# A change to a kernel

A Trainium2 kernel in Tile. Each change is traced through the code before it is run; then its result is given, and at the end why.

## The inputs

From the reference program:

~~~python
D_MODEL = 1024
BATCH = 1
SEQ = 1024
DEPTH = 1
GLA_HEADS = 4
GLA_DK = D_MODEL // 2
GLA_DV = D_MODEL
GLA_HK = GLA_DK // GLA_HEADS
GLA_HV = GLA_DV // GLA_HEADS
GLA_RANK = 16
GLA_TAU = 16.0
GLA_CHUNK = 64
SB_HEADS = 8
SB_WIDTH = D_MODEL
SB_HD = SB_WIDTH // SB_HEADS
SB_BLOCK = 128
N_BRANCH = 2
EPS = 1e-6
SPLIT_SIZES = [GLA_DK, GLA_DK, GLA_DV, GLA_DV, GLA_RANK,
               SB_WIDTH, SB_WIDTH, SB_WIDTH, SB_WIDTH, N_BRANCH * D_MODEL]
SPLIT_IDX = [int(v) for v in np.cumsum(SPLIT_SIZES)[:-1]]
IN_COLS = int(sum(SPLIT_SIZES))
kernel_name = "gla_stickbreaking_gated_hybrid"
_drawn_inputs = setup_inputs
def setup_inputs(seed: int = 0) -> dict:
    key = jax.random.key(seed)
    ks = jax.random.split(key, 12)
    f = jnp.float32
    x = jax.random.normal(ks[0], (BATCH, SEQ, D_MODEL), f)
    norm_g = 1.0 + 0.02 * jax.random.normal(ks[1], (D_MODEL,), f)
    w_in = jax.random.normal(ks[2], (D_MODEL, IN_COLS), f) * D_MODEL ** -0.5
    w_dec_up = jax.random.normal(ks[3], (GLA_RANK, GLA_DK), f) * GLA_RANK ** -0.5
    b_dec = 0.1 * jax.random.normal(ks[4], (GLA_DK,), f)
    gla_norm_g = 1.0 + 0.02 * jax.random.normal(ks[5], (GLA_HV,), f)
    w_pa = jax.random.normal(ks[6], (GLA_DV, D_MODEL), f) * GLA_DV ** -0.5
    w_pb = jax.random.normal(ks[7], (SB_WIDTH, D_MODEL), f) * SB_WIDTH ** -0.5
    b_gate = 0.01 * jax.random.normal(ks[8], (N_BRANCH * D_MODEL,), f)
    w_o = jax.random.normal(ks[9], (D_MODEL, D_MODEL), f) * D_MODEL ** -0.5
    final_g = 1.0 + 0.02 * jax.random.normal(ks[10], (D_MODEL,), f)
    return {"x": x, "norm_g": norm_g, "w_in": w_in, "w_dec_up": w_dec_up, "b_dec": b_dec,
            "gla_norm_g": gla_norm_g, "w_pa": w_pa, "w_pb": w_pb, "b_gate": b_gate,
            "w_o": w_o, "final_g": final_g}
def setup_inputs(seed=0):
    import zlib
    import numpy as np
    out = dict(_drawn_inputs(seed))
    spreads = {}
    factors = {'norm_g': 3.724, 'b_dec': 4.247, 'gla_norm_g': 23.771, 'b_gate': 27.805, 'final_g': 8.518}
    for name, (base, spread) in spreads.items():
        noise = np.random.default_rng([zlib.crc32(name.encode()), seed]).standard_normal(out[name].shape)
        drawn = base * np.exp(spread * noise) if base else spread * noise
        out[name] = __import__('jax').numpy.asarray(drawn.astype(out[name].dtype))
    for name, factor in factors.items():
        out[name] = (out[name] * factor).astype(out[name].dtype)
    return out
~~~

## The kernel

This version passes the check below. Parts that the changes do not touch are left out, as marked.

~~~python
import math
from contextlib import ExitStack
import concourse.bass as bass
import concourse.tile as tile
from concourse import mybir
from concourse._compat import with_exitstack
from concourse.masks import make_identity
F32 = mybir.dt.float32
F32R = mybir.dt.float32r
AF = mybir.ActivationFunctionType
ALU = mybir.AluOpType
PSUM = bass.MemoryType.PSUM
P = 128
T = 1024
D = 1024
KB = D // P
NT = T // P
HALF = 512
EPS = 1e-6
GLA_H = 4
SB_H = 8
DV = 256
CH = 64
NCH = T // CH
TAU = 16.0
RANK = 16
C_GQ, C_GK, C_GV, C_GG, C_GR = 0, 512, 1024, 2048, 3072
C_SQ, C_SK, C_SV, C_SG, C_MA, C_MB = 3088, 4112, 5136, 6160, 7184, 8208
# ... lines 29 to 35 stand in the diff
    def __init__(self, items):
        self.items = list(items)
    def run(self, n=None):
        while self.items and (n is None or n > 0 or not self.items[0][1]):
            f, unit = self.items.pop(0)
            f()
            if unit and n is not None:
                n -= 1
class Pairs:
    def __init__(self, jobs, late):
        self.jobs = [j() for j in jobs]
        self.late = late
        self.at = 0
        self.first = [j["load"] for j in self.jobs[:2]] + self.jobs[0]["split"][:3]
    def run(self, n=None, mid=(), post=()):
        while self.at < 7 * len(self.jobs) and (n is None or n > 0):
            i, u = divmod(self.at, 7)
            nxt = self.jobs[i + 1] if i + 1 < len(self.jobs) else None
            if u == 0:
                self.jobs[i]["split"][3]()
            elif nxt and u in (2, 4, 6):
                nxt["split"][u // 2 - 1]()
            if u == 1 and i + 2 < len(self.jobs):
                self.jobs[i + 2]["load"]()
            for fn, arg in mid:
                fn(arg)
            due = self.late.pop(0) if self.late else None
            self.jobs[i]["unit"](u)
            for fn, arg in post:
                fn(arg)
            if due:
                due()
            self.at += 1
            if n is not None:
                n -= 1
@with_exitstack
def hybrid_layer(ctx: ExitStack, tc: tile.TileContext, x, norm_g, w_in, w_up, b_dec,
                 gla_g, w_pa, w_pb, b_gate, w_o, final_g, out):
    nc = tc.nc
    x2 = x[0]
    o2 = out[0]
    inv_sqrt = 1.0 / math.sqrt(P)
    edge = ctx.enter_context(tc.tile_pool(name="edge", bufs=1, side="right"))
    edge.tile([P, EDGE // 4], F32, tag="edge", name="edge")
    const = ctx.enter_context(tc.tile_pool(name="const", bufs=1))
    dram = ctx.enter_context(tc.tile_pool(name="dram", bufs=1, space=bass.MemoryType.DRAM))
    ps = ctx.enter_context(tc.tile_pool(name="ps", bufs=2, space=PSUM))
    sw = ctx.enter_context(tc.tile_pool(name="sw", bufs=3, reuse_waits="tile"))
    ev = ctx.enter_context(tc.tile_pool(name="ev", bufs=5, reuse_waits="tile"))
# ... lines 85 to 102 left out
    d_s = {nm: dram_set("s" + nm, 2, [P, 2, HALF]) for nm in ("S3", "A22")}
# ... lines 104 to 126 left out
        return sw.tile([P, KB, DV], F32, tag="raw", name="raw", bufs=2)
    def w_tile(s):
        return sw.tile([P, KB, P], F32R, tag="w" + s, name="w" + s)
    def load_w(w, c0, eng=nc.vector, raw=None):
        raw = raw_tile()[:, :, 0:P] if raw is None else raw
# ... lines 132 to 136 left out
        raw = raw_tile()
# ... lines 138 to 170 left out
    def rstd_of(ssq, inv_n, r):
        nc.vector.tensor_scalar(r, ssq, inv_n, EPS, op0=ALU.mult, op1=ALU.add)
        nc.gpsimd.tensor_tensor(r, r, nhalf, op=ALU.pow)
    def pair_job(w, c0, evict, before=None):
# ... lines 175 to 179 left out
            tt = sw.tile([P, 4, 4, P], F32, tag="tt", name="tt", bufs=1)
# ... lines 181 to 196 left out
        splits = [lambda: two(("B11", "B21"), t["b"][:, :, 0]), lambda: two(("T2", "T1"), t["tt"][:, 0:2]),
                  b22, lambda: two(("T3", "T4"), t["tt"][:, 2:4])]
# ... lines 199 to 209 left out
        def unit(u):
            if before:
                before(u)
            if u == 0:
                product("x", "B11", "A11", first=True)
# ... lines 215 to 218 left out
            elif u == 2:
                product("x", "T2", "S2")
                keep("s2", "x")
            elif u == 3:
                product("z", "T1", "S1", first=True)
                keep("s5", "z")
            elif u == 4:
                product("x", "T3", "S3")
                evict(1, 1, t["x"], t["s5"])
            elif u == 5:
                product("z", "B22", "S4")
                evict(1, 0, t["z"], t["s2"])
            else:
                product("x", "T4", "A22")
# ... lines 233 to 240 left out
        return ev.tile([P, 2, HALF], F32R, tag="o", name="o", bufs=3)
# ... lines 242 to 252 left out
    def slot(i, shape, name, dt=F32):
# ... lines 254 to 259 left out
    comb = {"A11": hq[0, 0], "A12": hq[0, 1], "A22": hq[1, 1]}
# ... lines 261 to 263 left out
    vend = const.tile([P, SB_H, NT], F32, tag="vend", name="vend")
# ... lines 265 to 270 left out
    VPRODUCTS = [("A11", "B11"), ("A12", "B21"), ("A22", "T4"), ("S1", "T1"), ("S2", "T2"), ("S4", "B22"), ("S3", "T3")]
# ... lines 272 to 274 left out
            t = sw.tile([P, 4, 4, P], F32, tag="tt", name="vq", bufs=1).rearrange("p a b c -> p (a b c)")
# ... lines 276 to 290 left out
    def vq_sum(nm):
        x1, x2_, where = {"T1": ("B12", "B11", "B11"), "T2": ("B22", "T1", None), "T4": ("B21", "T2", "B21"),
                          "T3": ("B22", "B12", "B12")}[nm]
        dst = vq[where] if where else vq_tile(nm)
        nc.vector.tensor_sub(dst, vq[x1], vq[x2_])
        vq[nm] = dst
# ... lines 297 to 314 left out
    with tc.tile_pool(name="p0", bufs=3, reuse_waits="tile") as p0:
# ... lines 316 to 323 left out
        nc.sync.dma_start(gb, norm_g.partition_broadcast(P))
# ... lines 325 to 341 left out
        def norm_b(tb, g=None):
            out_, in_, gain = ((xss[tb], xts[tb], gb) if g is None else
                               (by_parity(a)[:, g] for a in (xss[tb], xts[tb], gb)))
            nc.vector.scalar_tensor_tensor(out_, in_, rs[tb], gain, op0=ALU.mult, op1=ALU.mult)
# ... lines 346 to 418 left out
    def qk_pair(c0, i, dst):
        def evict(J, n, bank, add):
# ... lines 421 to 423 left out
            nc.sync.dma_start(dst[2 * i + J][:, :, half(n)], o.bitcast(F32))
        return pair_job(w_in, c0 + i * DV, evict)
    def gqk_pair(c0, i, scale, d_e, dst):
        es = {}
        def before(u):
            if u in (0, 3, 4, 5):
                J, n = {0: (0, 0), 3: (1, 1), 4: (1, 0), 5: (0, 1)}[u]
                es[J, n] = ev.tile([P, HALF], F32, tag="f", name="f")
                nc.sync.dma_start(es[J, n], d_e[2 * i + J][:, half(n)])
        def evict(J, n, bank, add):
            h, e = 2 * i + J, es.pop((J, n))
            nc.vector.scalar_tensor_tensor(e, total(bank, add), scale, e, op0=ALU.mult, op1=ALU.mult)
            nc.sync.dma_start(dst[h][:, half(n)], e)
        return pair_job(w_in, c0 + i * DV, evict, before)
    def silu(v, dst):
        o = stage().bitcast(F32)
        nc.scalar.activation(o[:, 0], v, AF.Sigmoid)
        nc.vector.tensor_mul(o[:, 1], v, o[:, 0])
        nc.sync.dma_start(dst, o[:, 1])
    def gg_pair(h):
        return pair_job(w_in, C_GG + h * DV,
                        lambda J, n, bank, add: silu(total(bank, add), d_gg[h][:, J, half(n)]))
    def merge_pair(c0, i, dst):
        def evict(J, n, bank, add):
            if add is None:
                add = ev.tile([P, HALF], F32, tag="f", name="f")
                nc.scalar.activation(add, bank, AF.Copy)
            else:
                total(bank, add)
            nc.sync.dma_start(dst[2 * i + J][:, half(n)], add)
        return pair_job(w_in, c0 + i * DV, evict)
    def sg_pair(i):
        return pair_job(w_in, C_SG + i * DV,
                        lambda J, n, bank, add: silu(total(bank, add), d_sg[2 * i + J][:, half(n)]))
    def sv_pair(i):
        held = []
        def evict(J, n, bank, add):
            if add is None:
                add = ev.tile([P, HALF], F32, tag="f", name="f")
                nc.scalar.activation(add, bank, AF.Copy)
            else:
                total(bank, add)
            h = 2 * i + J
            nc.vector.tensor_copy(vend[:, h, 4 * n:4 * n + 4], add[:, P - 1:HALF:P])
            held.append((J, n, h, add))
            if (J, n) != (1, 1):
                while held:
                    diff(*held.pop())
# ... lines 472 to 481 stand in the diff
                    nc.tensor.transpose(pt[:, b * P:(b + 1) * P], d[:, b * P:(b + 1) * P], ident)
                o = stage()
                split(pt, o[:, 0], o[:, 1])
                for e in range(2):
                    nc.sync.dma_start(d_v[h][:, 4 * n:4 * n + 4, e],
                                      o[:, e].bitcast(F32).rearrange("p (b c) -> p b c", c=P))
            late.append(turn)
        return pair_job(w_in, C_SV + i * DV, evict)
    def gla_qk(i):
        return [gqk_pair(C_GQ, i, inv_sqrt, d_e1, d_gq), gqk_pair(C_GK, i, 1.0, d_e2, d_gk)]
    late = []
    pairs = Pairs([merge_pair(C_MA, i, d_ga) for i in range(3)] +
                  gla_qk(0) + [gg_pair(0), gg_pair(1)] + gla_qk(1) + [gg_pair(2), gg_pair(3)] +
                  [f for i in range(4) for f in (qk_pair(C_SQ, i, d_q), qk_pair(C_SK, i, d_k))] +
                  [sg_pair(i) for i in range(3)] + [merge_pair(C_MB, i, d_gb) for i in range(4)] +
                  [sv_pair(i) for i in range(4)] + [merge_pair(C_MA, 3, d_ga)], late)
    s1 = slot(6, [P, 4 * HALF], "s1").rearrange("p (t c) -> p t c", t=4)
    DEST = {"S1": (2, 4), "S2": (0, 1), "S4": (6, 7), "S3": (3, 5)}
    def h_sum(nm, t):
        a11, a12, a21, a22 = (wh[n, g, t] for n, g in ((0, 0), (0, 1), (1, 0), (1, 1)))
        if nm == "S1":
            nc.vector.tensor_add(a22, a21, a22)
        elif nm == "S2":
            nc.vector.tensor_sub(a22, a22, a11)
        elif nm == "S4":
            nc.vector.tensor_sub(a12, a12, a22)
        else:
            wh["S3", t] = ev.tile([P, HALF], F32, tag="f", name="f").rearrange("p (j c) -> p j c", c=P)
            nc.vector.tensor_sub(wh["S3", t], a11, a21)
    def h_split(nm, t):
        if nm not in comb:
            comb[nm] = tuple((a21b if i < 2 else sp).tile([P, 4, HALF], F32R, tag=SLOTS[i], name=nm, bufs=1)
                             for i in DEST[nm])
        src = {"S1": lambda: wh[1, 1, t], "S2": lambda: wh[1, 1, t], "S3": lambda: wh["S3", t],
               "S4": lambda: wh[0, 1, t]}[nm]()
        split(src, *(a[:, :, t * P:(t + 1) * P] for a in comb[nm]))
    def v_put(n, J, t, c):
        nc.sync.dma_start(d_gv[:, 4 * n + t, DV + J * VH:DV + (J + 1) * VH], c)
    vx = [ps.tile([P, HALF], F32, tag=tag, name="vx")[:, 0:VH] for tag in ("tr", "tr", "z", "z")]
    vy, keep4 = {}, {}
    def v_bank(u, t):
        if u in (0, 4, 6):
            return vx[t]
        if u != 5:
            vy[t] = (ps.tile([P, HALF], F32, tag="av", name="vy", bufs=1) if t == 3 else
                     ps.tile([P, HALF], F32, tag="pp", name="pp", bufs=3))[:, 0:VH]
        return vy[t]
    def v_item(u, jp, t, bank):
# ... lines 530 to 558 left out
    def stack(dst, src, rows):
        for r0, part in zip((0, 32, 64), rows):
            if part == "h":
                nc.scalar.activation(dst[r0:r0 + RANK], src, AF.Copy)
        r0 = 32 * rows.index("l")
        nc.vector.tensor_sub(dst[r0:r0 + RANK], src, dst[0:RANK].bitcast(F32))
# ... lines 565 to 568 left out
    def at(k, fn, *args):
        due[k].append((fn, args))
    for k, nm in ((0, "T1"), (1, "T2"), (6, "T4"), (17, "T3")):
# ... lines 572 to 575 left out
    for nm, ks, ls in (("S1", (3, 3, 4, 8), (10, 10, 15, 16)), ("S2", (19, 19, 20, 21), (23, 23, 24, 26)),
                       ("S4", (27, 27, 28, 29), (30, 30, 31, 32)), ("S3", (34, 34, 35, 36), (38, 38, 39, 40))):
# ... lines 578 to 585 left out
    for k, fn in zip((40, 46, 49, 53, 55), pairs.first):
        at(k, fn)
# ... lines 588 to 590 left out
    for k in range(60):
# ... lines 592 to 599 left out
        for fn, args in due[k]:
            fn(*args)
# ... lines 602 to 625 left out
    def decay_b(h):
        nc.scalar.activation(E[h], E[h], AF.Exp, scale=-1.0)
    def decay_c(h):
        nc.scalar.activation(E[h], E[h], AF.Ln, bias=1.0)
    def decay_d(h):
        nc.vector.scalar_tensor_tensor(E[h], U[h], 0.0, E[h], op0=ALU.min, op1=ALU.subtract)
    def decay_e(h):
        nc.vector.tensor_tensor_scan(U[h], rmask, E[h], 0.0, op0=ALU.mult, op1=ALU.add)
    def decay_f(h):
        nc.scalar.activation(E[h], U[h], AF.Exp, scale=1.0 / TAU)
        nc.scalar.activation(U[h], U[h], AF.Exp, scale=-1.0 / TAU)
# ... lines 637 to 642 left out
    for h, at, mids in ((0, (1, 2, 3, 4, 5, 5, 6, 7, 8), True), (2, (13, 14, 15, 16, 17, 16, 18, 21, 23), False)):
        for i, fn, h_ in ((0, logit, h), (1, logit, h + 1), (1, decay_a, h), (2, decay_b, h), (2, decay_a, h + 1),
                          (3, decay_b, h + 1), (3, decay_c, h), (4, decay_c, h + 1)):
            djobs[at[i]][0].append((fn, h_))
# ... lines 647 to 652 left out
    TSUMS = ((0, 1, 0), (1, 3, 1), (3, 3, 0), (2, 2, 3))
# ... lines 654 to 660 left out
    def tp_sum(j, i):
        dst, x1, x2_ = TSUMS[i]
        nc.vector.tensor_sub(tp[j][:, dst], tp[j][:, x1], tp[j][:, x2_])
# ... lines 664 to 673 left out
    for k, jobs in enumerate(djobs):
        pairs.run(1, *jobs)
        for fn, args in pjobs.get(k, ()):
            fn(*args)
# ... lines 678 to 693 left out
    def t_sum(k, i):
        dst, x1, x2_ = TSUMS[i]
        nc.vector.tensor_sub(wt[k][:, dst], wt[k][:, x1], wt[k][:, x2_])
    def t_store(k, i):
        nc.sync.dma_start((d_tp[:, 3] if k == 8 else d_t[k])[:, 2 * i:2 * i + 2], wt[k][:, 2 * i:2 * i + 2])
    tjobs = [[] for _ in range(GLA_AT - len(djobs))]
    for k in range(9):
        at = max(0, 4 * k - 1)
# ... lines 702 to 706 left out
    for jobs in tjobs:
        pairs.run(1)
        for fn, args in jobs:
            fn(*args)
# ... lines 711 to 723 left out
    def split2(src, shape, tag, bufs=2):
# ... lines 725 to 777 left out
    def mm3(dst, a, b, start=True, stop=True):
        nc.tensor.matmul(dst, a[0], b[0], start=start, stop=False)
        nc.tensor.matmul(dst, a[0], b[1], start=False, stop=False)
        nc.tensor.matmul(dst, a[1], b[0], start=False, stop=stop)
    def gl_out(h, b):
        t, st_ = gblk[h, b], gh[h]
        if b + 1 < NT:
            pu = ps.tile([P, HALF], F32, tag="z", name="pu")
            mm3(pu[:, 0:DV], t["kn"], t["v"])
        po = ps.tile([P, HALF], F32, tag="av", name="po", bufs=1)
        mm3(po[:, 0:DV], t["am"], t["v"], stop=b == 0)
        if b:
            mm3(po[:, 0:DV], t["qs"], st_["Ss"], start=False)
        if b == 0:
            S = st_["S"] = gv.tile([P, DV], F32, tag="S", name="S", bufs=1)
            nc.vector.tensor_copy(S, pu[:, 0:DV])
        elif b + 1 < NT:
            S = st_["S"]
            nc.vector.scalar_tensor_tensor(S, S, st_["fac"][:, 2, b, 0:1], pu[:, 0:DV],
                                           op0=ALU.mult, op1=ALU.add)
        if b + 1 < NT:
            st_["Ss"] = split2(S, [P, DV], "Ss", 1)
        on = t["on"] = gv.tile([P, DV], F32, tag="on", name="on", bufs=1)
        ssq = gv.tile([P, 1], F32, tag="ssq", name="ssq")
        nc.scalar.activation(on, po[:, 0:DV], AF.Square, accum_out=ssq)
        r = gv.tile([P, 1], F32, tag="r", name="r")
        rstd_of(ssq, 1.0 / DV, r)
        nc.vector.tensor_scalar(on, po[:, 0:DV], r, None, op0=ALU.mult)
    def gl_gate(h, b):
        t = gblk[h, b]
        pt = ps.tile([P, HALF], F32, tag="tr", name="tr")
        for j in range(2):
            js = slice(j * P, (j + 1) * P)
            nc.tensor.transpose(pt[:, js], t["on"][:, js], ident)
        for j in range(2):
            js = slice(j * P, (j + 1) * P)
            nc.vector.scalar_tensor_tensor(t["g"][:, j], pt[:, js], vcol[:, 20 + j:21 + j], t["g"][:, j],
                                           op0=ALU.mult, op1=ALU.mult)
        o = stage()[:, :, 0:DV].rearrange("p s (e c) -> p s e c", e=2)
        split(t["g"], o[:, 0], o[:, 1])
        for e in range(2):
            nc.sync.dma_start(d_ogl[e][:, :, h, b * P:(b + 1) * P], o[:, :, e].bitcast(F32))
        if b < 4:
            nc.sync.dma_start(d_g0[h][:, :, b * P:(b + 1) * P], t["g"])
    def gl_sum(h, b):
        if b < 4:
            return
        g, gp = (gblk[h, b][nm] for nm in ("g", "gp"))
# ... lines 826 to 832 stand in the diff
            return
        o = stage().rearrange("p e (s c) -> p e s c", c=P)
        for i, nm in enumerate(("g", "gp")):
            hi, lo = (o[:, e, 2 * i:2 * i + 2] for e in range(2))
            tc.keep_in_program_order(nc.scalar.activation(hi, t[nm], AF.Copy))
            tc.keep_in_program_order(nc.vector.tensor_sub(lo, t[nm], hi.bitcast(F32)))
        for e in range(2):
            nc.sync.dma_start(d_os[:, :, e, h, (b - 4) * P:(b - 3) * P], o[:, e].bitcast(F32))
    gl_half(0, 0)
    gl_load(*steps[0])
    pairs.run(4)
    gl_load(*steps[1])
    gl_local(*steps[0])
    pairs.run(2)
    for s, (h, b) in enumerate(steps):
        if s + 2 < len(steps):
            gl_load(*steps[s + 2])
        if b % 4 == 1 and s + 4 < len(steps):
            h2, b2 = steps[s + 4]
            gl_half(h2, b2 // 4)
        if s + 1 < len(steps):
            gl_local(*steps[s + 1])
        pairs.run(2)
        if s > 1:
            gl_sums_out(*steps[s - 2])
        gl_g(h, b)
        pairs.run(2)
        if s:
            gl_gate(*steps[s - 1])
        gl_out(h, b)
        if s:
            gl_sum(*steps[s - 1])
    pairs.run(3)
    gl_sums_out(*steps[-2])
    gl_gate(*steps[-1])
    gl_sum(*steps[-1])
    pairs.run(2)
    gl_sums_out(*steps[-1])
    gl_ctx.close()
    sl_ctx, sr_ctx = ExitStack(), ExitStack()
    sl = sl_ctx.enter_context(tc.tile_pool(name="sl", bufs=2, reuse_waits="tile"))
    qts, kts, vts = {}, {}, {}
    def load_head(h):
        kts[h] = sl.tile([P, 2, T], F32R, tag="k", name="k")
        nc.sync.dma_start(kts[h].bitcast(F32), d_k[h])
        vts[h] = [sl.tile([P, NT // 2, 2, P], F32R, tag="v", name="v", bufs=3) for _ in range(2)]
        for i, v in enumerate(vts[h]):
            nc.sync.dma_start(v.bitcast(F32), d_v[h][:, 4 * i:4 * i + 4])
# ... lines 881 to 906 left out
    near = [(sw.tile([P, 4 * HALF], F32R, tag="tt", name="ath", bufs=1),
             sw.tile([P, 4 * HALF], F32R, tag="raw", name="atl", bufs=2)),
            tuple(sb.tile([P, 13 * P], F32R, tag="at" + s, name="at" + s, bufs=1) for s in "hl")]
# ... lines 910 to 914 left out
    def scores(h, i):
# ... lines 916 to 918 left out
        om = bets[h, i] = sb.tile([P, T], F32, tag="be", name="be", bufs=4)
        npc = 1 if L <= HALF else 2
        w = L // npc
        for pc in reversed(range(npc)):
# ... lines 923 to 928 left out
            nc.scalar.activation(om[:, off + pc * w:off + (pc + 1) * w], zt[:, 0:w], AF.Sigmoid, scale=-inv_sqrt)
        rest = om[:, off:T][:, ::-1]
        nc.vector.tensor_tensor_scan(rest, rest, m1[:, off:T][:, ::-1], 1.0, op0=ALU.mult, op1=ALU.max)
    def turn(h, i):
        be = bets.pop((h, i))
        g, q = divmod(i, 4)
        L = (i + 1) * P
        def go(tag, keys, dst):
# ... lines 937 to 940 left out
            split(pt[:, 0:len(keys) * P].rearrange("p (a b) -> p a b", a=len(keys)), *dst)
# ... lines 942 to 944 left out
    def values(h, g):
# ... lines 946 to 960 left out
        for q in range(4):
            cs = slice(q * P, (q + 1) * P)
            nc.vector.scalar_tensor_tensor(gate[:, cs], pav[:, cs], vend[:, h, 4 * g + q:4 * g + q + 1], gate[:, cs],
                                           op0=ALU.add, op1=ALU.mult)
# ... lines 965 to 967 left out
        raw = raws[key] = raw_tile().rearrange("p a b -> p (a b)")[:, 0:2 * len(ns) * HALF].rearrange(
            "p (e t) -> p e t", e=2)
# ... lines 970 to 972 left out
        raw = raws.pop(key)
# ... lines 974 to 986 left out
    def unit(key, quads, n, fn):
        return (lambda: fn(proj_t(ws[key], quads, n)), True)
# ... lines 989 to 993 left out
    AO = {"A11": ("a11", 0, 0), "A12": ("a21", 1, 0), "A22": ("a21", 1, 1), "S1": ("a11", 1), "S2": ("a12", 2),
          "S3": ("a22", 0), "S4": ("a12", 3)}
# ... lines 996 to 1003 left out
    def wq_dma(nm, ii, raw):
        raw = raw.rearrange("p k c -> p (k c)").rearrange("p (j c) -> p j c", j=4)
        if nm[0] == "T":
            nc.sync.dma_start(raw, d_tp[:, :, ("T1", "T3", "T4", "T2").index(nm), ii * DV:(ii + 1) * DV])
# ... lines 1008 to 1018 left out
    def wload(nm, ii):
        def go():
            raw = wk.pop(0)
            wq_split(nm, ii, wq_dma(nm, ii, raw))
            wk.append(raw)
        return (go, False)
# ... lines 1025 to 1037 left out
        return ev.tile([P, HALF], F32, tag="f", name="f")
# ... lines 1039 to 1043 left out
            if J:
                nc.sync.dma_start(o[:, 1], d_u[i][:])
    def out_put(J, n, i, pt, add, gate_, res):
        eb = 2 * i + J
        tc.keep_in_program_order(nc.scalar.activation(gate_, gate_, AF.Sigmoid, bias=vcol[:, eb:eb + 1]))
        nc.vector.tensor_add(res, pt, add)
        nc.vector.tensor_mul(res, res, gate_)
        nc.sync.dma_start(d_ma[eb][:, half(n)], res)
    def pa_a(i):
        pt = pa_mm("A11", "B11", i)
        ps1[i] = f_tile()
        nc.scalar.activation(ps1[i], pt, AF.Copy)
        pt, u = pa_mm("S2", "T2", i), f_tile()
        nc.vector.tensor_add(u, pt, ps1[i])
        nc.sync.dma_start(d_u[i][:], u)
    def pa_b(i):
        out_load()
        o = og[0, 0, i]
        out_put(0, 0, i, pa_mm("A12", "B21", i), ps1.pop(i), o[:, 0], o[:, 1])
    def pa_c(i):
        out_load()
        o = og[1, 0, i]
        pt, w = pa_mm("S1", "T1", i), f_tile()
        nc.vector.tensor_add(w, pt, o[:, 1])
        nc.sync.dma_start(d_w[i][:], w)
        out_put(1, 0, i, pa_mm("S4", "B22", i), w, o[:, 0], o[:, 1])
    pd = {}
    def pd_load(i, Js=(1, 0)):
        def go():
            d = pd.setdefault(i, {})
            for J in Js:
                if J:
                    d["o"] = stage().bitcast(F32)
                nm, src = (("u", d_u), ("w", d_w))[J]
                d[nm] = (f_tile() if i != 2 else
                         sw.tile([P, 4, P], F32, tag="d" + "hl"[J], name="pd", bufs=1).rearrange("p a c -> p (a c)"))
                nc.sync.dma_start(d["o"][:, J], d_ga[2 * i + J][:, half(1)])
                nc.sync.dma_start(d[nm], src[i][:])
        return (go, False)
    def pa_d(i, J):
        d = pd[i]
        d["pt"] = pa_mm("S3", "T3", i) if J else pa_mm("A22", "T4", i, d["pt"])
        out_put(J, 1, i, d["pt"], d["wu"[1 - J]], d["o"][:, J], d["wu"[1 - J]])
    def unit_of(fn, *args):
        return (lambda: fn(*args), True)
    A, B, C = ([unit_of(fn, i) for i in range(4)] for fn in (pa_a, pa_b, pa_c))
    line = [gate_load(6), gate_load(7), gate(6, 0), gate(7, 0), o_dma("A11"), o_dma("S2"), gate(6, 1), wload("B11", 0),
            gate(7, 1), (out_load, False), wload("T2", 0), wload("B21", 0), o_dma("A12"),
# ... lines 1092 to 1099 stand in the diff
    st.run(2)
    scores(*steps[0])
    scores(*steps[1])
    for s, (h, i) in enumerate(steps):
        if i % 2 == 0 and s + 6 < len(steps):
            h2, i2 = steps[s + 6]
            load_q(h2, i2 // 2)
        if i == 3 and h + 1 < SB_H:
            load_head(h + 1)
        if s + 2 < len(steps):
            scores(*steps[s + 2])
        st.run(PA_PLAN.get((h, i), 0))
        turn(h, i)
        if i == 2 and h:
            values(h - 1, 1)
        elif i == 5:
            values(h, 0)
    values(SB_H - 1, 1)
    wk.clear()
    sl_ctx.close()
    sr_ctx.close()
    pq = ctx.enter_context(tc.tile_pool(name="pq", bufs=1, side="right", reuse_waits="tile"))
    px = ctx.enter_context(tc.tile_pool(name="px", bufs=1, side="right", reuse_waits="tile"))
    fg = pq.tile([P, D], F32, tag="fg", name="fg", bufs=1)
    ssq = pq.tile([P, NT, 2], F32, tag="ssq", name="ssq", bufs=1)
    mo_ctx = ExitStack()
    mo = mo_ctx.enter_context(tc.tile_pool(name="mo", bufs=1, reuse_waits="tile"))
    def place(i, nm):
        pool, tag = ((px, "x0"), (px, "x1"), (hp, "a11"), (hp, "a12"), (hp, "a22"), (a21b, "a21"))[i]
        return quarter(pool, nm, tag)
    def in_w():
        return [tuple(sw.tile([P, KB, P], F32R, tag=tag, name=tag).rearrange("p k c -> p (k c)")
                      .rearrange("p (j c) -> p j c", j=2) for tag in ("wh", "wl")) for _ in range(2)]
    oraw, op = {}, {}
    PLACES = {"bA11": 0, "bB11": 1, "bA12": 2, "bB21": 3, "bS2": 4, "bT2": 5, "bS1": 1, "bT1": 2, "bS3": 3,
              "bS4": 4, "bB22": 5, "bA22": 2, "bT4": 3,
              "A11": 0, "A12": 1, "B11": 4, "B21": 5, "T2": 2, "S2": 3, "T1": 4, "S1": 0, "B22": 5, "S4": 1, "T3": 2,
              "S3": 3, "A22": 0}
    WQ = {"B11": (0, 0), "B21": (1, 0), "B22": (1, 1)}
    def mo_tile(nm, j):
        return mo.tile([P, HALF], F32, tag=f"{nm}{j}", name=nm)
    def a_load(nm, js):
        n, e = int(nm[1]) - 1, int(nm[2]) - 1
        for j in js:
            oraw["b" + nm, j] = mo_tile(nm, j)
            last = nc.sync.dma_start(oraw["b" + nm, j], d_osb[2 * j + e][:, half(n)])
        return last.ins
# ... lines 1147 to 1153 stand in the diff
                eng.tensor_tensor(dst, oraw[pre + x1, j], oraw[pre + x2_, j], op=fn)
                oraw[pre + nm, j] = dst
    def o_load(nm, tag="raw"):
        raw = (raw_tile().rearrange("p k c -> p (k c)") if tag == "raw" else
               sw.tile([P, 4, 4, P], F32, tag="tt", name="tt", bufs=1).rearrange("p q a c -> p (q a c)"))
        oraw[nm] = raw = raw.rearrange("p (j c) -> p j c", j=4)
        b, core = nm[0] == "b", nm.lstrip("b")
        if core[0] == "T":
            for j in range(4):
                nc.sync.dma_start(raw[:, j], d_t[j + (0 if b else 4)][:, ("T1", "T3", "T4", "T2").index(core)])
        elif core in WQ:
            e, J = WQ[core]
            for j in range(4):
                rows = slice((2 * j + e) * P, (2 * j + e + 1) * P)
                if b:
                    nc.sync.dma_start(raw[:, j].rearrange("p (i c) -> p i c", c=P),
                                      w_pb[rows].rearrange("p (i e c) -> p e i c", e=2, c=P)[:, J])
                else:
                    nc.sync.dma_start(raw[:, j], w_o[rows, half(J)])
        else:
            for i in range(2):
                nc.sync.dma_start(raw[:, 2 * i:2 * i + 2], d_s[nm][i][:])
    def o_ends(nm, js):
        if nm not in op:
            op[nm] = (in_w() if nm == "bT3" else quarter(po[0], "wT4", "ad") if nm == "T4" else
                      place(PLACES[nm], nm))
        if isinstance(js, int):
            src = oraw[nm, js] if (nm, js) in oraw else oraw[nm][:, js]
            return (*(a[:, js] for a in op[nm]), src)
        i = js[0]
        hi, lo = op[nm][i] if isinstance(op[nm], list) else (a[:, 2 * i:2 * i + 2] for a in op[nm])
        return hi, lo, oraw[nm][:, 2 * i:2 * i + 2]
    def o_hi(nm, js):
        hi, _, src = o_ends(nm, js)
        nc.scalar.activation(hi, src, AF.Copy)
    def o_lo(nm, js):
        hi, lo, src = o_ends(nm, js)
        nc.vector.tensor_sub(lo, src, hi.bitcast(F32))
    def o_split(nm, jss):
        for js in jss:
            o_hi(nm, js)
# ... lines 1195 to 1213 stand in the diff
    o_split("bB11", AB[:1])
    pa_d(1, 0)
# ... lines 1216 to 1237 stand in the diff
    PRODUCTS = [("A11", "B11"), ("A12", "B21"), ("S2", "T2"), ("S1", "T1"), ("S3", "T3"), ("S4", "B22"), ("A22", "T4")]
    xa = [ps.tile([P, HALF], F32, tag=tag, name="xa") for tag in ("tr", "tr", "z", "z")]
    za, gates, kept = {}, {}, {}
    def a_product(u, i):
        a, b_ = (op["b" + nm] for nm in PRODUCTS[u])
        first = u in (0, 1, 3)
        if u in (1, 3):
            za[i] = (ps.tile([P, HALF], F32, tag="av", name="za", bufs=1) if u == 3 and i == 3 else
                     ps.tile([P, HALF], F32, tag="pp", name="pp", bufs=3))
        bank = za[i] if u in (1, 3, 5) else xa[i]
        for j in range(4):
            (ah, al), (bh, bl) = part_of(a, j, slice(0, HALF)), part_of(b_, j, slice(i * P, (i + 1) * P))
            nc.tensor.matmul(bank, bh, ah, start=first and j == 0, stop=False, skip_group_check=True)
            nc.tensor.matmul(bank, bh, al, start=False, stop=False, skip_group_check=True)
            nc.tensor.matmul(bank, bl, ah, start=False, stop=j == 3, skip_group_check=True)
    OUT = {1: (0, 0, "A11", "A11"), 4: (1, 1, "A22", "N"), 5: (1, 0, "A12", "A12"), 6: (0, 1, "A21", "A21")}
    def gate_load(u, i):
        if u in OUT:
            J, n = OUT[u][:2]
            o = gates[u, i] = stage().bitcast(F32)
            nc.sync.dma_start(o[:, 0], d_gb[2 * i + J][:, half(n)])
            nc.sync.dma_start(o[:, 1], d_ma[2 * i + J][:, half(n)])
    def gate_sig(u, i):
        if u in OUT:
            eb = 2 * i + OUT[u][0]
            nc.scalar.activation(gates[u, i][:, 0], gates[u, i][:, 0], AF.Sigmoid, bias=vcol[:, 8 + eb:9 + eb])
    def a_keep(u, i):
        if u in (0, 2):
            if u == 0 and i == 0:
                kept["k"] = [sw.tile([P, 2, HALF], F32, tag=tag, name="kept") for tag in ("wh", "wl")]
            kept[i] = kept["k"][i // 2][:, i % 2]
            nc.scalar.activation(kept[i], xa[i], AF.Copy)
        elif u == 3:
            kept["z", i] = ev.tile([P, HALF], F32, tag="f", name="f")
            nc.scalar.activation(kept["z", i], za[i], AF.Copy)
    def a_merge(u, i):
        if u not in OUT:
            return
        _, _, nm, where = OUT[u]
        o = gates.pop((u, i))
        bank = xa[i] if u in (4, 6) else za[i]
        if u != 6:
            t = kept["z", i] if u == 4 else kept[i]
            nc.vector.tensor_add(t, bank, t)
            bank = t
        nc.vector.tensor_mul(o[:, 0], bank, o[:, 0])
        m = oraw[nm, i] = mo_tile(where, i)
        nc.vector.tensor_add(m, o[:, 0], o[:, 1])
        if u == 4:
            nc.sync.dma_start(d_s["A22"][i // 2][:, i % 2], m)
    ys, last_y = {}, []
    py = []
    def y_load(n, t):
        if n == 0 or t < 2:
            y = sw.tile([P, D], F32, tag=("wh", "wl")[t % 2], name="y")
            ys[n, t] = [y[:, half(J)] for J in range(2)]
        elif t == 2:
            ys[n, t] = [sw.tile([P, 4, P], F32, tag="d" + e, name="yd", bufs=1).rearrange("p a c -> p (a c)")
                        for e in "hl"]
        else:
            y = py[0].tile([P, D], F32, tag="y", name="y")
            last_y.append(y)
            ys[n, t] = [y[:, half(J)] for J in range(2)]
        r0 = n * HALF + t * P
        for J in range(2):
            nc.sync.dma_start(ys[n, t][J], x2[r0:r0 + P, half(J)])
    parts = {0: [("bS2", 0), ("bS2", 1)], 1: [("bS2", 2), ("bS2", 3)], 2: [("bT2", (0,))], 3: [("bT2", (1,))],
             8: [("bS1", 0), ("bS1", 1), ("A11", 0)], 9: [("bS1", 2), ("bS1", 3), ("A11", 1)],
             10: [("bT1", (0,)), ("A11", 2)], 11: [("bT1", (1,)), ("A11", 3)],
             12: [("bS3", 0), ("bS3", 1), ("bT3", (0,))], 13: [("bS3", 2), ("bS3", 3), ("bT3", (1,))],
             14: [("bS4", 0), ("bS4", 1), ("bB22", (0,))], 15: [("bS4", 2), ("bS4", 3), ("bB22", (1,))],
             **{16 + j: [("bA22", j)] for j in range(4)}, **{20 + j: [("bT4", j)] for j in range(4)},
             24: [("B11", (0,))], 25: [("B11", (1,))], 26: [("B21", (0,))], 27: [("B21", (1,))],
             28: [("A12", 0), ("A12", 1)], 29: [("A12", 2), ("A12", 3)], 30: [("T2", (0,))], 31: [("T2", (1,))],
             32: [("S2", 0), ("S2", 1)], 33: [("S2", 2), ("S2", 3)], 34: [("T1", (0,))], 35: [("T1", (1,))],
             36: [("S1", 0), ("S1", 1)], 37: [("S1", 2), ("S1", 3)], 38: [("B22", (0,))], 39: [("B22", (1,))],
             40: [("S4", 0), ("S4", 1)], 41: [("S4", 2), ("S4", 3)], 42: [("T3", (0,))], 43: [("T3", (1,))],
             44: [("S3", (0,))], 45: [("S3", (1,)), ("T4", (0,))], 46: [("T4", (1,))], 47: [("A22", (0,))],
             48: [("A22", (1,))]}
    loads = {6: ("bB22", "tt"), 10: ("bT4",), 14: ("B11",), 16: ("B21", "tt"), 24: ("T2",), 26: ("T1",),
             28: ("B22", "tt"), 32: ("T3",), 38: ("T4",), 41: ("S3", "tt"), 43: ("A22",)}
    merged = {**{28 + j: (j, ("S1", "S2")) for j in range(4)}, **{33 + j: (j, ("S4",)) for j in range(4)},
              **{37 + j: (j, ("S3",)) for j in range(4)}}
    def his(k):
        for nm, js in parts.get(k, []):
            o_hi(nm, js)
# ... lines 1324 to 1329 stand in the diff
            if nms == ("S3",):
                nc.sync.dma_start(d_s["S3"][j // 2][:, j % 2], oraw.pop(("S3", j)))
        if k in loads:
            o_load(*loads[k])
    items = [(u, i) for u in range(7) for i in range(4)]
    his(0)
    for k, it in enumerate(items):
        if k + 3 < len(items):
            gate_load(*items[k + 3])
        a_product(*it)
        a_keep(*it)
        if k == 23:
            los(k)
        a_merge(*it)
        if k != 23:
            los(k)
        if k + 1 < len(items):
            gate_sig(*items[k + 1])
        his(k + 1)
        if k >= 24:
            y_load(0, k - 24)
    xb = [ps.tile([P, HALF], F32, tag=tag, name="xb") for tag in ("tr", "tr", "z", "z")]
    zb, pre = {}, {}
    def product(bank, a, b, t, first, cols=slice(0, HALF)):
        bank = bank[:, cols]
        for j in range(4):
            (ah, al), (bh, bl) = part_of(op[a], j, slice(t * P, (t + 1) * P)), part_of(op[b], j, cols)
            nc.tensor.matmul(bank, ah, bh, start=first and j == 0, stop=False, skip_group_check=True)
            nc.tensor.matmul(bank, ah, bl, start=False, stop=False, skip_group_check=True)
            nc.tensor.matmul(bank, al, bh, start=False, stop=j == 3, skip_group_check=True)
    def fresh_bank():
        return ps.tile([P, HALF], F32, tag="pp", name="pp", bufs=3)
    def add(n, t, J, bank):
        nc.vector.tensor_add(ys[n, t][J], bank, ys[n, t][J])
    def square(n, t, J):
        i = n * 4 + t
        junk = ps.tile([P, HALF], F32, tag="av", name="junk", bufs=1)
        nc.scalar.activation(junk, ys[n, t][J], AF.Square, accum_out=ssq[:, i, J:J + 1])
    def factor(n, t, J):
        i = n * 4 + t
        if (n, t) not in pre:
            pre[n, t] = pq.tile([P, 2], F32, tag="pre", name="pre", bufs=8)
            nc.vector.tensor_scalar(pre[n, t][:, 0:1], ssq[:, i, J:J + 1], D * EPS, None, op0=ALU.add)
        else:
            r = pre[n, t][:, 1:2]
            nc.vector.tensor_scalar(r, ssq[:, i, J:J + 1], pre[n, t][:, 0:1], 1.0 / D, op0=ALU.add, op1=ALU.mult)
            nc.gpsimd.tensor_tensor(r, r, nhalf, op=ALU.pow)
    def put(n, t, eng, J):
        r0 = n * HALF + t * P
        eng.dma_start(o2[r0:r0 + P, half(J)], ys[n, t][J])
    def scale(n, t, J):
        y = ys[n, t][J]
        nc.vector.scalar_tensor_tensor(y, y, pre[n, t][:, 1:2], fg[:, half(J)], op0=ALU.mult, op1=ALU.mult)
# ... lines 1383 to 1385 left out
        add(n, t, J, zb.pop(t) if u in (1, 4) else zb[t] if u == 3 else xb[t])
# ... lines 1387 to 1391 left out
    def evict_c(u, t):
        if u == 4:
            for J in range(2):
                scale(0, t, J)
                put(0, t, nc.sync, J)
        elif u == 5:
            nc.vector.tensor_mul(ys[1, t][1], ys[1, t][1], fg[:, half(1)])
        elif u == 6:
            scale(1, t, 0)
            put(1, t, nc.sync, 0)
            nc.scalar.activation(ys[1, t][1], ys[1, t][1], AF.Copy, scale=pre[1, t][:, 1:2])
            put(1, t, nc.scalar, 1)
    def item(u, t):
# ... lines 1405 to 1407 left out
        product(bank, *(("A11", "B11"), ("A12", "B21"), ("S2", "T2"), ("S1", "T1"), ("S4", "B22"), ("S3", "T3"),
                        ("A22", "T4"))[u], t, u in (0, 1, 3))
# ... lines 1410 to 1431 left out
            py.append(ctx.enter_context(tc.tile_pool(name="py", bufs=1, reuse_waits="tile")))
# ... lines 1433 to 1437 left out
    r = pre[1, 3][:, 1:2]
    for i in range(2):
        cs = slice(i * 2 * P, (i + 1) * 2 * P)
        bank = (xb[3], fresh_bank())[i]
        product(bank, "A22", "T4", 3, i == 1, cs)
# ... lines 1443 to 1445 left out
        if i == 0:
            for e in late:
                evict_c(*e)
            nc.vector.tensor_add(sq[:, 2:3], sq[:, 0:1], pre[1, 3][:, 0:1])
            nc.vector.tensor_mul(y[:, cs], y[:, cs], fg[:, cs])
        else:
            nc.vector.tensor_scalar(r, sq[:, 1:2], sq[:, 2:3], 1.0 / D, op0=ALU.add, op1=ALU.mult)
            nc.gpsimd.tensor_tensor(r, r, nhalf, op=ALU.pow)
            nc.vector.tensor_mul(y[:, cs], y[:, cs], fg[:, cs])
    cut = 5 * P
    nc.vector.tensor_scalar(y[:, 0:cut], y[:, 0:cut], r, None, op0=ALU.mult)
    nc.scalar.activation(y[:, cut:D], y[:, cut:D], AF.Copy, scale=r)
# ... lines 1458 to 1461 left out
_INS = ["x", "norm_g", "w_in", "w_dec_up", "b_dec", "gla_norm_g", "w_pa", "w_pb", "b_gate",
        "w_o", "final_g"]
# ... lines 1464 to 1479 left out
~~~

## The check

Each version is built for the chip and then run in the instruction-level simulator with its race detector on. The run must end, and the outputs must be finite and agree with the reference within bounds. A version can fail by a data race, a semaphore race, a deadlock, NaN or inf, wrong values, a read of memory that it has not written, or a refusal by the build. The simulator fills memory that was never written with NaN and refuses most reads of bytes that still belong to an earlier tile. Tile gives a tile its slot at its first write; tiles of one tag take their slots in the order in which the code first writes them, while other ready work may be reordered; a deadlock over slots is found when the kernel is built.

## Change 1, to the kernel above

~~~diff
--- before.py
+++ after.py
@@ -29,7 +29,7 @@
 PA_PLAN = {**{(h, 6): 2 if h == 5 else 1 for h in range(8)}, **{(h, 3): 1 for h in (0, 1, 2, 4, 6)}}
 BANKS = {"pp": 3, "z": 2}
 WARM = (13, 4)
-GLA_AT = 67
+GLA_AT = 69
 EDGE = 224
 SCRATCH = 1024
 class Line:
@@ -472,10 +472,7 @@
         def diff(J, n, h, add):
             d = ev.tile([P, HALF], F32, tag="f", name="f")
             nc.vector.tensor_sub(d[:, 1:HALF], add[:, 0:HALF - 1], add[:, 1:HALF])
-            if n:
-                nc.vector.tensor_sub(d[:, 0:1], vend[:, h, 3:4], add[:, 0:1])
-            else:
-                nc.vector.tensor_scalar(d[:, 0:1], add[:, 0:1], -1.0, None, op0=ALU.mult)
+            nc.scalar.activation(d[:, 0:1], add[:, 0:1], AF.Identity, scale=-1.0, bias=vend[:, h, 3:4] if n else 0.0)
             def turn():
                 pt = ps.tile([P, HALF], F32, tag="tr", name="tr")
                 for b in range(4):
@@ -826,7 +823,7 @@
         for dst, x1, x2_, fn in ((g[:, 1], g[:, 0], g[:, 1], ALU.add), (g[:, 0], gp[:, 0], g[:, 0], ALU.subtract),
                                  (gp[:, 0], g[:, 1], gp[:, 0], ALU.subtract),
                                  (gp[:, 1], gp[:, 1], gp[:, 0], ALU.subtract)):
-            nc.gpsimd.tensor_tensor(dst, x1, x2_, op=fn)
+            tc.keep_in_program_order(nc.gpsimd.tensor_tensor(dst, x1, x2_, op=fn))
     def gl_sums_out(h, b):
         t = gblk.pop((h, b))
         if b < 4:
@@ -1092,8 +1089,7 @@
             A[0], B[0], A[1], wload("B11", 1), wload("T2", 1), B[1], wload("B21", 1), o_dma("S3"),
             A[2], B[2], A[3], wload("T1", 0), wload("B22", 0), o_dma("S1"), o_dma("S4"), B[3], wload("T1", 1),
             C[0], o_dma("A22"), C[1], wload("B22", 1), wload("T3", 0), C[2], C[3], wload("T4", 0),
-            wload("T3", 1), pd_load(0), pd_load(1),
-            pd_load(2)]
+            wload("T3", 1), pd_load(0), pd_load(1)]
     st = Line(line)
     wk += [wraw.rearrange("p k c -> p (k c)")[:, i * KB * P:(i + 1) * KB * P].rearrange("p (k c) -> p k c", c=P)
            for i in range(2)]
@@ -1147,7 +1143,7 @@
     def sums(pre, js, nms, eng):
         for j in js:
             for nm in nms:
-                x1, x2_, fn, where = {"S1": ("A21", "A22", ALU.add, None), "S3": ("A11", "A21", ALU.subtract, "A21"),
+                x1, x2_, fn, where = {"S1": ("A21", "A22", ALU.add, None), "S3": (*(("A22", "S2") if pre else ("A11", "A21")), ALU.subtract, "A21"),
                                       "S2": ("S1", "A11", ALU.subtract, "A11" if pre else "A22"),
                                       "S4": ("A12", "S2", ALU.subtract, "A12")}[nm]
                 dst = oraw[pre + where, j] if where else mo_tile("A22" if pre == "" else "N", j)
@@ -1195,19 +1191,22 @@
             o_lo(nm, js)
     po = []
     ALL, AB = range(4), ((0,), (1,))
-    a_load("A11", ALL)
+    with tc.issue_after(a_load("A11", ALL)):
+        pd_load(2)[0]()
     o_load("bB11")
     wlast = wq_dma("T4", 1, mo.tile([P, KB, P], F32, tag="wr", name="wlast"))
     a_load("A12", ALL)
     a_load("A21", range(3))
-    last_a = a_load("A22", range(3))
+    a_load("A22", range(3))
+    a_load("A21", [3])
+    last_a = a_load("A22", [3])
     manual = ExitStack()
     manual.enter_context(tc.manual_schedule(engines={mybir.EngineType.Activation, mybir.EngineType.DVE,
                                                      mybir.EngineType.PE}))
+    pa_d(0, 1)
     o_split("bA11", (0, 1))
-    pa_d(0, 1)
+    pa_d(1, 1)
     o_split("bA11", (2, 3))
-    pa_d(1, 1)
     wq_split("T4", 1, wlast)
     pa_d(0, 0)
     pd_load(3, (1,))[0]()
@@ -1216,22 +1215,19 @@
     pd_load(3, (0,))[0]()
     with tc.issue_after(last_a):
         o_load("bB21")
-        a_load("A21", [3])
-        a_load("A22", [3])
         o_load("bT2", "tt")
-    sums("b", range(3), ("S1", "S3", "S2"), nc.gpsimd)
+        nc.sync.dma_start(fg, final_g.partition_broadcast(P))
+    o_split("bB11", AB[1:])
     pa_d(2, 1)
-    o_split("bB11", AB[1:])
-    nc.sync.dma_start(fg, final_g.partition_broadcast(P))
+    o_split("bA12", (0, 1))
     pa_d(3, 1)
-    o_split("bA12", (0, 1))
+    o_split("bA12", (2, 3))
+    o_load("bT1")
     pa_d(2, 0)
-    o_split("bA12", (2, 3))
-    sums("b", [3], ("S1", "S3", "S2"), nc.gpsimd)
-    o_load("bT1")
+    sums("b", [0], ("S1", "S2"), nc.vector)
     pa_d(3, 0)
     o_split("bB21", AB)
-    sums("b", ALL, ("S4",), nc.gpsimd)
+    sums("b", range(1, 4), ("S1", "S2"), nc.vector)
     o_load("bT3")
     def part_of(w, j, cols):
         return (v[:, j % 2, cols] for v in w[j // 2]) if isinstance(w, list) else (v[:, j, cols] for v in w)
@@ -1324,6 +1320,8 @@
     def los(k):
         for nm, js in parts.get(k, []):
             o_lo(nm, js)
+        if 4 <= k < 12:
+            sums("b", [k % 4], ("S3" if k < 8 else "S4",), nc.vector)
         if k in merged:
             j, nms = merged[k]
             sums("", [j], nms, nc.vector)
~~~

### Trace

1. The diff, hunk by hunk.
 - `GLA_AT` 67 to 69: the length of `tjobs`.
 - `diff` in `sv_pair`: column 0 of `d` now comes from one ScalarE activation instead of a VectorE op.
 - `gl_sum`: the GpSimd ops are wrapped in `keep_in_program_order`.
 - `line` loses `pd_load(2)`, which now follows `a_load("A11", ALL)`.
 - `sums`: with a prefix, S3 is computed from A22 and S2.
 - The block before the products: loads and splits are reordered, and the "b" sums S1 and S2 move from GpSimd to VectorE.
 - `los`: S3 for k = 4..7 and S4 for k = 8..11 are now issued inside the product loop, on VectorE.

2. `GLA_AT`. The loop `for jobs in tjobs: pairs.run(1)` gets two more trips. `Pairs.run` stops at `self.at < 7 * len(self.jobs)`, with 3+2+2+2+2+8+3+4+4+1 = 31 jobs, so 217 units. Two more calls move units earlier, and calls past unit 217 do nothing. The filling of `tjobs` (lines 702 to 706) is left out. No fault shows in the printed lines.

3. `diff`. `nc.scalar.activation(d[:, 0:1], add[:, 0:1], AF.Identity, scale=-1.0, bias=vend[:, h, 3:4] if n else 0.0)` gives -add + vend for n = 1 and -add for n = 0, the old values. The bias is a [128, 1] fp32 operand in SBUF, which ScalarE takes. Is `vend` column 3 written first? For J = 1, (1,1) is held. Then (1,0) writes columns 0 to 3 with `tensor_copy`, and the `while held` loop pops (1,0) and then (1,1). For J = 0, u = 5 and u = 6 do not evict out of order in any printed line, and the old code needed the same column at the same place. Tile tracks the VectorE to ScalarE dependency, and the transposes read `d` after both writers. Closed.

4. `gl_sum`. The four ops keep their operands and order, all on SBUF tiles. The wrapper is already used on other instructions in the kernel. Nothing about the values changes.

5. `pd_load(2)`. For i = 2 it takes one `stage()` tile and the tags "dh" and "dl". It still follows `pd_load(0)` and `pd_load(1)` and precedes `pd_load(3, (1,))`, so stage order is 0, 1, 2, 3 as before. `a_load` returns `last.ins`, the argument that `issue_after` takes, and the DMAs are on the same sync engine. The first reader is `pa_d(2, 1)`, later. Closed.

6. Reordered loads. Do the "raw" slots (bufs 2) hold? bB11 is the first, bB21 the second, and bT1 the third, which needs bB11 released. `o_split("bB11", AB[:1])` and `o_split("bB11", AB[1:])` both stand before `o_load("bT1")`. `bA21` and `bA22` j = 3 are loaded before any sum reads them. `fg` has its own tile. Closed.

7. New S3 algebra. S1 = A21 + A22 and S2 = S1 - A11, so A22 - S2 = A11 - A21, which is the old S3. A22 must still be whole: bA22's tile is tag "A22j", and the next tile of that tag is S1 of the second product set at k = 28, after the bA22 splits at k = 16 to 19. For `pre == ""` the tuple stays ("A11", "A21"). The values are right provided S2's bytes are still there.

8. Where does bS2 live? `"S2": ("S1", "A11", ALU.subtract, "A11" if pre else "A22")` with `pre = "b"` gives `dst = oraw["bA11", j]`, the tile that `a_load("A11", ...)` made through `mo_tile("A11", j)`: pool `mo`, `bufs=1`, tag "A11j". So `oraw["bS2", 0]` is the only slot of tag "A110". Overwriting A11 itself is safe, since `o_split("bA11", ...)` ran before the sums.

9. Who takes that tag next? `OUT = {1: (0, 0, "A11", "A11"), ...}`, and `a_merge` runs `m = oraw[nm, i] = mo_tile(where, i)` followed by `nc.vector.tensor_add(m, o[:, 0], o[:, 1])`. For u = 1 this is k = 4..7, with tags "A110" to "A113". In the old code the last readers of bS2 were the S4 sums before the loop and the splits in `parts[0]` and `parts[1]`, all over by k = 1.

10. First trip, k = 0: (0,0). `a_merge` returns since 0 is not in `OUT`, and `los(0)` reads bS2 j = 0, 1. At k = 1 it reads j = 2, 3. k = 2 and 3 handle bT2. No conflict so far.

11. Trip k = 4: (1,0). `a_product` and `a_keep` run. Since k is not 23, `a_merge(1, 0)` comes first: its third VectorE op is the first write of the new "A110" tile. `los(4)` follows and runs `sums("b", [0], ("S3",), nc.vector)`, which reads `oraw["bA22", 0]` and `oraw["bS2", 0]`, the old "A110" tile. At k = 8, `sums("b", [0], ("S4",), nc.vector)` reads `oraw["bS2", 0]` again.

12. What does the slot need? A tile's release depends on all its accessors, so the old "A110" is released only after S3 of k = 4 and S4 of k = 8. The new tile's `tensor_add` needs that release, as the tag has one slot. Both late readers stand behind that `tensor_add` on VectorE.

13. Could VectorE run the readers first? `manual.enter_context(tc.manual_schedule(engines={... Activation, ... DVE, ... PE}))` was entered before the splits, and no printed line up to the loop's end closes it, so VectorE issues in the order of the code. The `tensor_add` waits for S3 and S4, and S3 and S4 wait behind the `tensor_add`. S3 also has no copy of bS2 elsewhere: the split `op["bS2"]` is not what `sums` reads. The cycle does not depend on timing.

14. A middle trip and the last. At k = 6, "A112" meets the same cycle, with S3 at k = 6 and S4 at k = 10. At k = 11, S4 for j = 3 reads "A113", which `a_merge(1, 3)` claimed at k = 7. All four tags are caught.

15. The other new late sums. S3 writes "A21j", reclaimed by u = 6 at k = 24, after the bS3 splits at 12 and 13. S4 writes "A12j", reclaimed by u = 5 at k = 20, after the splits at 14 and 15. S1's "N" tile is reclaimed at k = 16, after the splits at 8 and 9. Only A11 is held too long.

16. Weighing. Steps 2 to 7 and 15 leave no fault in the printed lines. Steps 8 to 13 give a slot cycle on "A110" at k = 4, certain under the manual VectorE order and met while slots are assigned, before any value exists. Wrong values or a stale read would need the new tile to take the slot early, which the release rule prevents. The forecast is a deadlock over slots, found by the build.

Verdict before the run: it deadlocks (chance of passing: 4 in 100).

### Result

The version deadlocked.

~~~text
DeadlockException: Deadlock detected!
Tile A11_10641 (needed by I-10642, InstTensorTensor from kernel.py::1281) is waiting for a slot of tag 'A110' of pool 'mo' (bufs=1); all of that tag's slots are held by A11_10283.
Tile o_10623 (needed by I-10624, InstDMACopy from kernel.py::1254) is waiting for a slot of tag 'o' (without tag= or offset=, a tile's tag is its name) of pool 'ev' (bufs=3); all of that tag's slots are held by o_10566, o_10587, o_10605.
Tile raw_10770 (needed by I-10771, InstDMACopy from kernel.py::1159) is waiting for a slot of tag 'raw' (without tag= or offset=, a tile's tag is its name) of pool 'sw' (bufs=2); all of that tag's slots are held by raw_10479, raw_10534.
Tile tt_10926 (needed by I-10927, InstDMACopy from kernel.py::1168) is waiting for a slot of tag 'tt' (without tag= or offset=, a tile's tag is its name) of pool 'sw' (bufs=1); all of that tag's slots are held by tt_10682.
If the tiles on a line above must be live at the same time, raise bufs= for their tag or give some of them another tag.
  line 1474, in kernel: with tile.TileContext(nc) as tc:
~~~

## Trying a fix

Steps 11 to 13 found it: A11_10641 waits for tag 'A110' (bufs=1), held by A11_10283, which is bS2 for j = 0. The repair must place both late readers, S3 and S4, before a_merge(1, j) on VectorE; k = 0..3 inside the loop does so.

~~~diff
--- before.py
+++ after.py
@@ -1321,6 +1321,6 @@
         for nm, js in parts.get(k, []):
             o_lo(nm, js)
-        if 4 <= k < 12:
-            sums("b", [k % 4], ("S3" if k < 8 else "S4",), nc.vector)
+        if k < 4:
+            sums("b", [k], ("S3", "S4"), nc.vector)
         if k in merged:
             j, nms = merged[k]
~~~

All four bS2 tiles have their last readers by k = 3, so the first write of "A110" at k = 4 waits only for earlier VectorE work. The waits on 'o', 'raw' and 'tt' look downstream of that stall. No tile is added; S3 and S4 still precede their splits at k = 12 to 15. The remaining risk is a second fault in the reordered loads, hidden behind the deadlock, which the printed lines do not show. Chance of passing: 88 in 100.

The patched version passed the check.

The pass confirms that the slot cycle is gone; it was not run on a chip, and it proves no other hunk alone. The patch cures the fault and keeps the S3 and S4 sums on VectorE in the loop; it gives up their spread over k = 4..11. The forecast's "waits only for earlier VectorE work" is false: `o_hi` reads bS2 on ScalarE, from `his(0)` and `his(1)`. Those reads stand before k = 4 as well, so no cycle returns. Another tag for u = 1 in `OUT` would also separate them, if space allows, so the "must" of the forecast is too strong.

## Why change 1 failed

One slot passes to the next tile of its tag only after all accessors of the tile that holds it; this comes from `bufs=1`, Tile's release rule and the message. Before the change, S3 took A11 and A21 and did not read S2, and the S4 sums ran before the loop, so nothing behind the merge on VectorE read the old tile.

On a chip. The build stops while the instructions are being ordered, so no program exists and nothing reaches a chip.

The trace in hindsight. The forecast was right, and steps 8 to 13 decided it.

A clause of step 3 is wrong, though no printed line contradicts the step's outcome. It says "For J = 0, u = 5 and u = 6 do not evict out of order in any printed line"; the printed u = 5 line is `evict(1, 0, t["z"], t["s2"])`, so J = 1. The J = 0 evictions lie in left-out lines. The closing for J = 0 stands on the step's other reason, which the diff shows: the old code read the same column at the same place. Step 2 rests on left-out lines, as it says. Step 7's equality holds in exact arithmetic; in fp32 the two forms may round differently, and the patched run shows the values within bounds.

Recounted and correct: 31 jobs, 217 units, and the splits and reclaims in steps 14 and 15. No second fault was named, and the run of the patched version showed none: the other edits pass this check together with the patch.

To carry over. When a sum is moved into a loop under a manual engine order, find the slot in which each operand really lives, in-place results included. With bufs=1, check that no accessor of the old tile has to wait, through the fixed engine order or a dependency, for the first write of the next tile of that tag. With bufs=n the same holds for the first write of the tile that needs its slot.
